# Transformer layer with differential and windowed attention and product-key experts

A Trainium2 kernel in Tile, and a series of changes to it.

The kernel computes one layer on 512 tokens: projections run as three-term matmuls on `hi`/`lo` splits and attention as single F32 matmuls, followed by a normalization, a product-key top-16 selection, an expert stage and a closing normalization. The first 192 tokens get their expert dot products from indirect gathers on the GPSIMD queue; the other 320 get them densely in a loop over 128 blocks of `u_T`. Weight tiles built by `make_g` go to `g_d` in DRAM, and a second loop over 128 blocks of `v_blk` multiplies them in and accumulates in six PSUM banks for the last three token tiles, while `acc0` collects the first tile from gathered rows. Python generators (`tk`, `gg`, `gt`) interleave the top-k, weight and gather work with the blocks. Tile tags with few slots, access-derived semaphore waits and NoSync edges from `paced` order the engines.

## The kernel

This version passes the check below.

~~~python
import math
from contextlib import ExitStack
import numpy as np
import concourse.bass as bass
import concourse.tile as tile
from concourse import mybir
from concourse.masks import make_identity
from concourse._compat import with_exitstack
F32 = mybir.dt.float32
F32R = mybir.dt.float32r
BF = mybir.dt.bfloat16
I32 = mybir.dt.int32
U32 = mybir.dt.uint32
AF = mybir.ActivationFunctionType
OP = mybir.AluOpType
AX = mybir.AxisListType
P = 128
D = 1024
S = 512
NT = S // P
KB = D // P
H = 8
K16 = 16
NKEY = 128
DT = NT - 1
TD = DT * P
TG = 16
NTG = TD // TG
EPS = 1e-5
ALPHA = 2.0 ** 0.25
LAM0 = 0.8 - 0.6 * math.exp(-0.0)
LOWEST = -3.0e38
NB = 32
GB = 8
NS = 80
GRATE = 0.54
HU = 64
T0U = P + HU
TU = S - T0U
LAST = 6
GBUF = 5
RA = 1.6
RB = 1.9
RV = 1.45
@with_exitstack
def layer(ctx: ExitStack, tc: tile.TileContext, A, out, dbg=None):
    nc = tc.nc
    dma = nc.sync.dma_start
    dbg = dbg or {}
    const = ctx.enter_context(tc.tile_pool(name="const", bufs=1))
    stream = ctx.enter_context(tc.tile_pool(name="stream", bufs=1))
    hpool = ctx.enter_context(tc.tile_pool(name="hpool", bufs=1))
    dram = ctx.enter_context(tc.tile_pool(name="dram", bufs=1, space=bass.MemoryType.DRAM))
    ident = const.tile([P, P], F32, name="ident")
    make_identity(nc, ident)
    iota = const.tile([P, P], F32, name="iota")
    mhalf = const.tile([P, 1], F32, name="mhalf")
    nc.vector.memset(mhalf, -0.5)
    modc = const.tile([P, 48], F32, name="modc")
    bada = const.tile([P, 48], F32, name="bada")
    x1_d = [dram.tile([P, D], F32, name=f"x1_d{t}") for t in range(NT)]
    h2_d = [dram.tile([P, D], F32, name=f"h2_d{t}") for t in range(2)]
    g2_d = dram.tile([1, D], F32, name="g2_d")
    a_d = [dram.tile([P, TU], F32, name=f"a_d{e}") for e in range(NS)]
    g_d = dram.tile([NTG, P, NKEY, TG], F32, name="g_d")
    pace = [None]
    def paced(ins):
        if pace[0] is not None:
            tc.add_manual_dep(ins.ins, pace[0].ins.name,
                              mybir.DependencyInfo(mybir.DependencyClass.NoSync, mybir.DependencyReason.DATA),
                              reason="spread over the blocks")
    def split(src, shape, eng_hi=None):
        hi = stream.tile(shape, F32R, name="hi", tag="hi", bufs=3)
        lo = stream.tile(shape, F32R, name="lo", tag="lo", bufs=3)
        nc.scalar.copy(hi, src)
        split.last = nc.vector.tensor_sub(lo, src, hi.bitcast(F32))
        return hi, lo
    def load_raw(src, shape):
        raw = stream.tile(shape, F32, name="raw", tag="raw", bufs=3)
        dma(raw, src)
        return raw
    def mm3(ps, lh, ll, rh, rl, first, last):
        nc.tensor.matmul(ps, lh, rh, start=first, stop=False)
        nc.tensor.matmul(ps, lh, rl, start=False, stop=False)
        nc.tensor.matmul(ps, ll, rh, start=False, stop=last)
    def rsqrt_eps(pool, src, n, scale=1.0):
        v = pool.tile([P, n], F32, name="rs_v", tag="rs_v", bufs=4)
        nc.vector.tensor_scalar(v, src, scale, EPS, op0=OP.mult, op1=OP.add)
        r = pool.tile([P, n], F32, name="rs_r", tag="rs_r", bufs=4)
        nc.gpsimd.tensor_tensor(r, v, mhalf.to_broadcast([P, n]), op=OP.pow)
        return r
    def normalize(pool, pre, half):
        st = pool.tile([P, 2, 6], F32, name="ln_st", tag="ln_st", bufs=2)
        for i in range(2):
            half(slice(i * 512, (i + 1) * 512), i)
            nc.vector.bn_stats(st[:, i, :], pre[:, i * 512:(i + 1) * 512])
        mv = pool.tile([P, 2], F32, name="ln_mv", tag="ln_mv", bufs=2)
        nc.vector.bn_aggr(mv, st)
        r = rsqrt_eps(pool, mv[:, 1:2], 1)
        nc.vector.tensor_scalar(pre, pre, mv[:, 0:1], r, op0=OP.subtract, op1=OP.mult)
    hh = hpool.tile([P, KB, S], F32R, name="hh", tag="hh")
    hl = hpool.tile([P, KB, S], F32R, name="hl", tag="hl")
    pro = ExitStack()
    psA = pro.enter_context(tc.tile_pool(name="psA", bufs=8, space=bass.MemoryType.PSUM))
    def bank(shape=None):
        t = psA.tile([P, 512], F32, name="bank", tag="bank", bufs=8)
        return t
    def row_of(pool, cols, name):
        row = pool.tile([P, D], F32, name=name, tag=name)
        for g in range(2):
            ps = bank()
            for i in range(4):
                k = g * 4 + i
                nc.tensor.matmul(ps[:, i * P:(i + 1) * P], cols[:, k:k + 1].to_broadcast([P, P]), ident,
                                 start=True, stop=True)
            nc.scalar.copy(row[:, g * 512:(g + 1) * 512], ps)
        return row
    at_stack = ExitStack()
    mixp = at_stack.enter_context(tc.tile_pool(name="mixp", bufs=1, reuse_waits="tile"))
    mh = mixp.tile([P, KB, S], F32R, name="mh")
    ml = mixp.tile([P, KB, S], F32R, name="ml")
    gp_stack = ExitStack()
    at = gp_stack.enter_context(tc.tile_pool(name="at", bufs=1, reuse_waits="tile"))
    pg = gp_stack.enter_context(tc.tile_pool(name="pg", bufs=1, reuse_waits="tile"))
    csil = pg.tile([P, D], F32, name="csil")
    dma(csil, A["c"].partition_broadcast(P))
    nc.scalar.activation(csil, csil, AF.Silu)
    dma(bada, A["b_ada"])
    scale1 = const.tile([P, KB], F32, name="scale1")
    scale2 = const.tile([P, KB], F32, name="scale2")
    def gemv(which, b):
        n = which * KB + b
        c1 = slice(n, n + 1)
        w = pg.tile([P, D], F32, name="wada", tag="wada", bufs=3)
        dma(w, A["w_adaT"][n])
        junk = pg.tile([P, D], F32, name="junk", tag="junk", bufs=1)
        paced(nc.vector.scalar_tensor_tensor(junk, w, 1.0, csil, op0=OP.mult, op1=OP.mult, accum_out=modc[:, c1]))
        if which in (1, 4):
            sc = scale1 if which == 1 else scale2
            nc.vector.tensor_scalar(sc[:, b:b + 1], modc[:, c1], bada[:, c1], 1.0, op0=OP.add, op1=OP.add)
        else:
            nc.vector.tensor_add(modc[:, c1], modc[:, c1], bada[:, c1])
    def rest_mod():
        for w in (2, 4, 3, 5):
            for b in range(KB):
                gemv(w, b)
                yield
    def cols(which):
        return modc[:, which * KB:(which + 1) * KB]
    def drain(g, n=None):
        i = 0
        while n is None or i < n:
            try:
                next(g)
            except StopIteration:
                return False
            i += 1
        return True
    rest = rest_mod()
    dvn = at.tile([P, NT, 640], F32, name="dvn")
    def proj_T(src, pool, name, tag, bufs):
        hi, lo = split(load_raw(src, [P, KB, P]), [P, KB, P])
        ps = bank()
        for k in range(KB):
            mm3(ps, hi[:, k, :], lo[:, k, :], hh[:, k, :], hl[:, k, :], k == 0, k == KB - 1)
            if k % 2:
                yield
        t = pool.tile([P, S], F32, name=name, tag=tag, bufs=bufs)
        nc.scalar.copy(t, ps)
        return t
    pe_order = ExitStack()
    pe_order.enter_context(tc.manual_schedule(engines={mybir.EngineType.PE}))
    pv = [bank() for _ in range(NT)]
    pt4 = [bank() for _ in range(4)]
    for c in range(4):
        for j in range(2):
            k = 2 * c + j
            gemv(1, k)
            gemv(0, k)
            xt = pg.tile([P, S], F32, name="xt", tag="xt", bufs=2)
            dma(xt, A["xT"][:, k, :])
            if j == 0:
                dv_hl = split(load_raw(A["w_dv"][c], [P, 2, 512]), [P, 2, 512])
                t4_hl = split(load_raw(A["w_k4"][c], [P, 2, 512]), [P, 2, 512])
            nc.vector.tensor_scalar(xt, xt, scale1[:, k:k + 1], modc[:, k:k + 1], op0=OP.mult, op1=OP.add)
            nc.scalar.copy(hh[:, k, :], xt)
            nc.vector.tensor_sub(hl[:, k, :], xt, hh[:, k, :].bitcast(F32))
            for t in range(NT):
                ts_ = slice(t * P, (t + 1) * P)
                mm3(pv[t], hh[:, k, ts_], hl[:, k, ts_], dv_hl[0][:, j, :], dv_hl[1][:, j, :], k == 0, k == KB - 1)
            for t in range(4):
                ts_ = slice(t * P, (t + 1) * P)
                mm3(pt4[t], t4_hl[0][:, j, ts_], t4_hl[1][:, j, ts_], hh[:, k, :], hl[:, k, :], k == 0, k == KB - 1)
    qk4 = []
    for t in range(4):
        q = at.tile([P, S], F32, name="qk", tag="qk", bufs=6)
        nc.scalar.copy(q, pt4[t])
        qk4.append(q)
    for t in range(NT):
        nc.scalar.copy(dvn[:, t, 0:512], pv[t])
    dma(iota, A["iota"].partition_broadcast(P))
    subg = at.tile([P, P], F32, name="subg")
    dma(subg, A["subln_g"].partition_broadcast(P))
    nc.vector.tensor_scalar_mul(subg, subg, 1.0 - LAM0)
    sink = at.tile([P, 8], F32, name="sink")
    dma(sink, A["sinks"].partition_broadcast(P))
    lv = at.tile([P, 4, 64], F32, name="lv")
    dma(lv, A["lam"].partition_broadcast(P))
    lj = at.tile([P, 64], F32, name="lj")
    ls = at.tile([P, 2], F32, name="ls")
    for i in range(2):
        nc.vector.scalar_tensor_tensor(lj, lv[:, 2 * i, :], 1.0, lv[:, 2 * i + 1, :], op0=OP.mult, op1=OP.mult,
                                       accum_out=ls[:, i:i + 1])
    nc.scalar.activation(ls, ls, AF.Exp)
    nlam = at.tile([P, 1], F32, name="nlam")
    nc.vector.scalar_tensor_tensor(nlam, ls[:, 1:2], -LAM0, ls[:, 0:1], op0=OP.add, op1=OP.subtract)
    def to_mix_T(k, m):
        ps = bank()
        for t in range(NT):
            nc.tensor.transpose(ps[:, t * P:(t + 1) * P], m[:, t, :], ident)
        nc.scalar.copy(mh[:, k, :], ps)
        nc.vector.tensor_sub(ml[:, k, :], ps, mh[:, k, :].bitcast(F32))
    def small(name, shape):
        return at.tile(shape, F32, name=name, tag=name, bufs=3)
    def diff_a(h, dq, dk):
        bias = at.tile([P, S], F32, name="dbias", tag="dbias", bufs=2)
        dma(bias, A["dbias"][h])
        mx, nmx, z, rz = (small(n, [P, 8]) for n in ("mx", "nmx", "z", "rz"))
        cc = small("cc", [P, NT])
        av = at.tile([P, 10, P], F32, name="a", tag="a", bufs=2)
        for qb in (3, 2, 1, 0):
            nk = (qb + 1) * P
            sm = []
            hs = slice(2 * qb, 2 * qb + 2)
            for m in range(2):
                j = 2 * qb + m
                rows = slice(64 * m, 64 * m + 64)
                ps = bank()
                nc.tensor.matmul(ps[:, :nk], dq[rows, qb * P:nk], dk[rows, :nk], start=True, stop=True)
                s = at.tile([P, S], F32, name="s", tag="s", bufs=4)
                pace[0] = nc.vector.tensor_tensor_reduce(s[:, :nk], ps[:, :nk], bias[:, (3 - qb) * P:], op0=OP.add, op1=OP.max,
                                               scale=0.125, scalar=LOWEST, accum_out=mx[:, j:j + 1])
                sm.append(s)
            fill()
            nc.vector.tensor_scalar_mul(nmx[:, hs], mx[:, hs], -1.0)
            for m in range(2):
                j = 2 * qb + m
                nc.scalar.activation(sm[m][:, :nk], sm[m][:, :nk], AF.Exp, bias=nmx[:, j:j + 1],
                                     accum_out=z[:, j:j + 1])
            nc.vector.reciprocal(rz[:, hs], z[:, hs])
            nc.vector.scalar_tensor_tensor(cc[:, qb:qb + 1], z[:, 2 * qb:2 * qb + 1], rz[:, 2 * qb + 1:2 * qb + 2],
                                           nlam, op0=OP.mult, op1=OP.mult)
            o0 = qb * (qb + 1) // 2
            a = av[:, o0:o0 + qb + 1, :].rearrange("p k c -> p (k c)")
            nc.vector.scalar_tensor_tensor(a, sm[1][:, :nk], cc[:, qb:qb + 1], sm[0][:, :nk],
                                           op0=OP.mult, op1=OP.add)
        return av, rz
    def diff_av(h, po, qb, aT):
        for kb in range(qb + 1):
            nc.tensor.matmul(po[:, qb * P:(qb + 1) * P], aT[:, kb * P:(kb + 1) * P],
                             dvn[:, kb, h * P:(h + 1) * P], start=(kb == 0), stop=(kb == qb))
    def diff_b(h, st):
        av, rz = st
        pend = None
        ss = small("ss", [P, NT])
        o = at.tile([P, NT, P], F32, name="o", tag="o", bufs=2)
        po = bank()
        for qb in (3, 2, 1, 0):
            nk = (qb + 1) * P
            o0 = qb * (qb + 1) // 2
            pt = bank()
            for kb in range(qb + 1):
                nc.tensor.transpose(pt[:, kb * P:(kb + 1) * P], av[:, o0 + kb, :], ident)
            aT = at.tile([P, S], F32, name="aT", tag="aT", bufs=3)
            nc.scalar.copy(aT[:, :nk], pt[:, :nk])
            fill()
            if pend:
                diff_av(h, po, *pend)
            pend = (qb, aT)
        fill()
        diff_av(h, po, *pend)
        for qb in range(NT):
            oj = at.tile([P, P], F32, name="oj", tag="oj", bufs=1)
            nc.scalar.activation(o[:, qb, :], po[:, qb * P:(qb + 1) * P], AF.Copy, scale=rz[:, 2 * qb:2 * qb + 1])
            nc.scalar.activation(oj, o[:, qb, :], AF.Square, accum_out=ss[:, qb:qb + 1])
        r = rsqrt_eps(at, ss, NT, 1.0 / P)
        for qb in range(NT):
            nc.vector.scalar_tensor_tensor(o[:, qb, :], o[:, qb, :], r[:, qb:qb + 1], subg, op0=OP.mult, op1=OP.mult)
        return h, o
    def swa_a(j, sq, sk):
        bias = at.tile([P, 2, 256], F32, name="wbias", tag="wbias", bufs=2)
        for g in range(2):
            dma(bias[:, g, :], A["wbias"][j + 4 * g])
        mx, nmx, z, rz, es = (small(n, [P, NT, 2]) for n in ("mx", "nmx", "z", "rz", "es"))
        sk2 = sink[:, j:j + 5:4]
        av = at.tile([P, NT, 2, 256], F32, name="a", tag="a", bufs=2)
        for qb in range(NT):
            k0 = max(qb - 1, 0)
            nk = (qb + 1 - k0) * P
            s = av[:, qb]
            pss = [bank() for _ in range(2)]
            for g in range(2):
                rows = slice(64 * g, 64 * g + 64)
                pg_ = pss[g][:, :nk]
                nc.tensor.matmul(pg_, sq[rows, qb * P:(qb + 1) * P], sk[rows, k0 * P:(qb + 1) * P],
                                 start=True, stop=True)
            for g in range(2):
                pg_ = pss[g][:, :nk]
                pace[0] = nc.vector.tensor_tensor_reduce(s[:, g, :nk], pg_, bias[:, g, 256 - nk:], op0=OP.add, op1=OP.max,
                                               scale=0.125, scalar=LOWEST, accum_out=mx[:, qb, g:g + 1])
            if qb % 2:
                fill()
            nc.vector.tensor_max(mx[:, qb, :], mx[:, qb, :], sk2)
            nc.vector.tensor_scalar_mul(nmx[:, qb, :], mx[:, qb, :], -1.0)
            for g in range(2):
                nc.scalar.activation(s[:, g, :nk], s[:, g, :nk], AF.Exp, bias=nmx[:, qb, g:g + 1],
                                     accum_out=z[:, qb, g:g + 1])
        nc.vector.tensor_add(es, nmx, sk2[:, None, :].to_broadcast([P, NT, 2]))
        nc.scalar.activation(es, es, AF.Exp)
        nc.vector.tensor_add(z, z, es)
        nc.vector.reciprocal(rz, z)
        return av, rz
    def swa_av(po, qb, aT):
        k0 = max(qb - 1, 0)
        nkb = qb + 1 - k0
        for g in range(2):
            for kb in range(nkb):
                c0 = qb * P + 64 * g
                nc.tensor.matmul(po[:, c0:c0 + 64], aT[:, g, kb * P:(kb + 1) * P],
                                 dvn[:, k0 + kb, 512 + 64 * g:576 + 64 * g], start=(kb == 0), stop=(kb == nkb - 1))
    def swa_b(j, st):
        av, rz = st
        pend = None
        o = at.tile([P, NT, P], F32, name="o", tag="o", bufs=2)
        po = bank()
        for qb in range(NT):
            k0 = max(qb - 1, 0)
            nkb = qb + 1 - k0
            nk = nkb * P
            pt = bank()
            for g in range(2):
                for kb in range(nkb):
                    nc.tensor.transpose(pt[:, g * 256 + kb * P:g * 256 + (kb + 1) * P],
                                        av[:, qb, g, kb * P:(kb + 1) * P], ident)
            aT = at.tile([P, 2, 256], F32, name="waT", tag="aT", bufs=3)
            nc.scalar.copy(aT[:, :, :nk], pt.rearrange("p (g c) -> p g c", g=2)[:, :, :nk])
            fill()
            if pend:
                swa_av(po, *pend)
            pend = (qb, aT)
        fill()
        swa_av(po, *pend)
        nc.vector.tensor_tensor(o.rearrange("p t (g e) -> p t g e", g=2),
                                po.rearrange("p (t g e) -> p t g e", t=NT, g=2),
                                rz[:, :, :, None].to_broadcast([P, NT, 2, 64]), op=OP.mult)
        return 4 + j, o
    proj = {0: (qk4[0], qk4[1]), 1: (qk4[2], qk4[3])}
    wo = []
    pw = {}
    def out_mm(t, ks):
        ts_ = slice(t * P, (t + 1) * P)
        if t not in pw:
            pw[t] = [bank() for _ in range(2)]
        for k in ks:
            for f in range(2):
                fs = slice(f * 512, (f + 1) * 512)
                mm3(pw[t][f], mh[:, k, ts_], ml[:, k, ts_], wo[k][0][:, fs], wo[k][1][:, fs], k == 0, k == KB - 1)
            yield
    def qk(b):
        return proj_T(A["w_inT"][b], at, "qk", "qk", 6)
    def filler():
        for u in (2, 3):
            q = yield from qk(u)
            k = yield from qk(4 + u)
            proj[u] = (q, k)
        svT = yield from proj_T(A["w_inT"][13], pg, "svT", "svT", 1)
        sk = yield from proj_T(A["w_inT"][12], at, "skp", "skp", 1)
        ps = bank()
        for t in range(NT):
            nc.tensor.transpose(ps[:, t * P:(t + 1) * P], svT[:, t * P:(t + 1) * P], ident)
        nc.scalar.copy(dvn[:, :, 512:640], ps.rearrange("p (t c) -> p t c", t=NT))
        for j in range(4):
            q = yield from qk(8 + j)
            proj[4 + j] = (q, sk)
    flow = filler()
    quota = [0.0, 0.0]
    def fill():
        quota[0] += quota[1]
        while quota[0] >= 1.0:
            quota[0] -= 1.0
            if not drain(flow, 1):
                return
    stage_a, stage_b = {}, {}
    per = (5, 5, 7, 10, 5, 4, 4, 0, 0, 0)
    for u in range(10):
        while u < 8 and u not in proj:
            drain(flow, 1)
        quota[1] = per[u] / (4.0 if u == 0 else 8.0)
        if u < 8:
            stage_a[u] = diff_a(u, *proj.pop(u)) if u < 4 else swa_a(u - 4, *proj.pop(u))
        if 0 <= u - 1 < 8:
            v = u - 1
            stage_b[v] = diff_b(v, stage_a.pop(v)) if v < 4 else swa_b(v - 4, stage_a.pop(v))
        if 0 <= u - 2:
            to_mix_T(*stage_b.pop(u - 2))
        drain(rest, 4)
    drain(flow)
    drain(rest)
    gp_stack.close()
    lt = at_stack.enter_context(tc.tile_pool(name="lt", bufs=1, reuse_waits="tile"))
    for k in range(KB):
        raw = load_raw(A["w_out"][k], [P, D])
        hi = lt.tile([P, D], F32R, name=f"wo_h{k}")
        lo = lt.tile([P, D], F32R, name=f"wo_l{k}")
        nc.scalar.copy(hi, raw)
        nc.vector.tensor_sub(lo, raw, hi.bitcast(F32))
        wo.append((hi, lo))
    ln1g = lt.tile([P, D], F32, name="ln1g")
    dma(ln1g, A["ln1_g"].partition_broadcast(P))
    ln1b = lt.tile([P, D], F32, name="ln1b")
    dma(ln1b, A["ln1_b"].partition_broadcast(P))
    lnc = lt.tile([P, 2, KB], F32, name="lnc")
    dma(lnc, A["ln1_c"])
    hs_c = lt.tile([P, 2, KB], F32, name="hs_c")
    nc.vector.tensor_mul(hs_c[:, 0], lnc[:, 0], scale2)
    nc.vector.tensor_mul(hs_c[:, 1], lnc[:, 1], scale2)
    nc.vector.tensor_add(hs_c[:, 1], hs_c[:, 1], cols(3))
    g1row = row_of(lt, cols(2), "g1row")
    h2h = hpool.tile([P, KB, S], F32R, name="h2h", tag="hh")
    h2l = hpool.tile([P, KB, S], F32R, name="h2l", tag="hl")
    def post_ln(t):
        pre = lt.tile([P, D], F32, name="pre", tag="pre", bufs=2)
        xt = lt.tile([P, D], F32, name="xin", tag="xin", bufs=2)
        dma(xt, A["x"][t])
        def half(s, i):
            nc.vector.tensor_mul(pre[:, s], pw[t][i], g1row[:, s])
            nc.vector.scalar_tensor_tensor(pre[:, s], xt[:, s], ALPHA, pre[:, s], op0=OP.mult, op1=OP.add)
        normalize(lt, pre, half)
        return pre, xt
    def post_T(t, pre):
        for g in range(2):
            ps = bank()
            for j in range(4):
                k = 4 * g + j
                nc.tensor.transpose(ps[:, j * P:(j + 1) * P], pre[:, k * P:(k + 1) * P], ident)
            hT = lt.tile([P, 4, P], F32, name="hT", tag="hT", bufs=2)
            for j in range(4):
                k = 4 * g + j
                nc.scalar.activation(hT[:, j, :], ps[:, j * P:(j + 1) * P], AF.Identity,
                                     bias=hs_c[:, 1, k:k + 1], scale=hs_c[:, 0, k:k + 1])
            d = (slice(None), slice(4 * g, 4 * g + 4), slice(t * P, (t + 1) * P))
            nc.scalar.copy(h2h[d], hT)
            nc.vector.tensor_sub(h2l[d], hT, h2h[d].bitcast(F32))
    def post_x(t, pre, x1):
        nc.vector.tensor_mul(x1, pre, ln1g)
        nc.vector.tensor_add(x1, x1, ln1b)
        dma(x1_d[t], x1)
        if "x1" in dbg:
            dma(dbg["x1"][t * P:(t + 1) * P, :], x1)
        if t == 0:
            rows2.append(row_of(lt, scale2, "sc2row"))
            rows2.append(row_of(lt, cols(3), "sh2row"))
        if t < 2:
            n = P if t == 0 else HU
            nc.vector.tensor_mul(pre[0:n], x1[0:n], rows2[0][0:n])
            nc.vector.tensor_add(pre[0:n], pre[0:n], rows2[1][0:n])
            dma(h2_d[t][0:n], pre[0:n])
        if t == 1:
            g2row = row_of(lt, cols(5), "sc2row")
            dma(g2_d, g2row[0:1, :])
    rows2 = []
    ln = {}
    drain(out_mm(0, range(KB)))
    ln[0] = post_ln(0)
    drain(out_mm(1, range(KB)))
    post_T(0, ln[0][0])
    ln[1] = post_ln(1)
    post_x(0, *ln[0])
    drain(out_mm(2, range(KB)))
    post_T(1, ln[1][0])
    post_x(1, *ln[1])
    ln[2] = post_ln(2)
    drain(out_mm(3, range(KB)))
    post_T(2, ln[2][0])
    ln[3] = post_ln(3)
    post_T(3, ln[3][0])
    pe_order.close()
    post_x(2, *ln[2])
    post_x(3, *ln[3])
    at_stack.close()
    gath = ctx.enter_context(tc.tile_pool(name="gath", bufs=1, reuse_waits="tile"))
    sel_stack = ExitStack()
    sel = sel_stack.enter_context(tc.tile_pool(name="sel", bufs=1, reuse_waits="tile"))
    vals = sel.tile([P, NT, 16, K16], F32, name="vals")
    idxs = sel.tile([P, NT, 16, K16], U32, name="idxs")
    lev = sel.tile([P, K16, K16], BF, name="lev")
    nc.vector.tensor_copy(lev, iota[:, 0:K16, None].to_broadcast([P, K16, K16]))
    def top16(src, v, ix):
        nc.vector.max(v[:, 0:8], src)
        nc.vector.max_index(ix[:, 0:8], v[:, 0:8], src)
        nc.vector.match_replace(src, v[:, 0:8], src, LOWEST)
        nc.vector.max(v[:, 8:16], src)
        nc.vector.max_index(ix[:, 8:16], v[:, 8:16], src)
    q_stack = ExitStack()
    pq = q_stack.enter_context(tc.tile_pool(name="pq", bufs=1, reuse_waits="tile"))
    skT = pq.tile([P, 16, NKEY], F32, name="skT")
    dma(skT, A["skT"])
    def scores(b, qT):
        ps = bank()
        for t in range(NT):
            nc.tensor.matmul(ps[:, t * P:(t + 1) * P], qT[:, t * P:(t + 1) * P], skT[:, b, :], start=True, stop=True)
        so = pq.tile([P, NT, NKEY], F32, name="so", tag="so", bufs=4)
        nc.scalar.copy(so.rearrange("p t n -> p (t n)"), ps)
        for t in (1, 2, 3, 0):
            top16(so[:, t, :], vals[:, t, b, :], idxs[:, t, b, :])
    early = {}
    def u_split(e):
        return split(load_raw(A["u_T"][e], [P, KB, P]), [P, KB, P])
    prev = None
    for b in range(16):
        raw = load_raw(A["w_pqT"][b], [P, KB, P])
        hi, lo = split(raw, [P, KB, P])
        ps = bank()
        for k in range(KB):
            mm3(ps, hi[:, k, :], lo[:, k, :], h2h[:, k, :], h2l[:, k, :], k == 0, k == KB - 1)
        qT = pq.tile([P, S], F32, name="qT", tag="qT", bufs=3)
        nc.scalar.copy(qT, ps)
        if b >= 14:
            early[b - 14] = u_split(b - 14)
        if prev:
            scores(*prev)
        prev = (b, qT)
    scores(*prev)
    q_stack.close()
    pro.close()
    psB_stack = ExitStack()
    psq = [psB_stack.enter_context(tc.tile_pool(name="psB", bufs=1, space=bass.MemoryType.PSUM, reuse_waits="tile")), 4, 4]
    ring_stack = ExitStack()
    ring = ring_stack.enter_context(tc.tile_pool(name="ring", bufs=1, side="right", reuse_waits="tile"))
    acts = {}
    pace_next = [pace[0]]
    def accbank():
        return psq[0].tile([P, 512], F32, name="acc", tag="acc", bufs=psq[2])
    def topk(t, pool):
        v4 = vals[:, t].rearrange("p (h two) k -> p h two k", two=2)
        ixb = sel.tile([P, H, 2, K16], BF, name="ixb", tag="ixb", bufs=1)
        nc.vector.tensor_copy(ixb, idxs[:, t].rearrange("p (h two) k -> p h two k", two=2))
        cand = sel.tile([P, H, 80], F32, name="cand", tag="cand", bufs=1)
        nc.vector.tensor_tensor(cand[:, :, 0:16], v4[:, :, 0, 0:1].to_broadcast([P, H, 16]), v4[:, :, 1, :], op=OP.add)
        nc.vector.tensor_tensor(cand[:, :, 16:72].rearrange("p h (a b) -> p h a b", b=8),
                                v4[:, :, 0, 1:8, None].to_broadcast([P, H, 7, 8]),
                                v4[:, :, 1, None, 0:8].to_broadcast([P, H, 7, 8]), op=OP.add)
        nc.vector.tensor_tensor(cand[:, :, 72:80], v4[:, :, 0, 8:16], v4[:, :, 1, 0:1].to_broadcast([P, H, 8]),
                                op=OP.add)
        yield 1.1
        tv = sel.tile([P, H, K16], F32, name="tv", tag="tv", bufs=1)
        tp = sel.tile([P, H, K16], U32, name="tp", tag="tp", bufs=1)
        for h in range(H):
            top16(cand[:, h, :], tv[:, h, :], tp[:, h, :])
            yield 0.75
        pf = sel.tile([P, H, K16], F32, name="pf", tag="pf", bufs=1)
        pu = sel.tile([P, H, K16], U32, name="pu", tag="pu", bufs=1)
        ex = sel.tile([P, H, K16], F32, name="ex", tag="ex", bufs=1)
        qf = sel.tile([P, H, K16], F32, name="qf", tag="qf", bufs=1)
        ab = sel.tile([P, 2, H, K16], BF, name="ab", tag="ab", bufs=1)
        nc.vector.tensor_copy(pf, tp)
        nc.vector.tensor_scalar(pu, pf, 8.0, 8.0, op0=OP.max, op1=OP.subtract)
        nc.vector.tensor_scalar(pu, pu, 3, None, op0=OP.logical_shift_right)
        nc.vector.tensor_copy(qf, pu)
        nc.vector.tensor_scalar(ex, pf, 72.0, 0.0, op0=OP.subtract, op1=OP.max)
        nc.vector.tensor_add(ab[:, 0], qf, ex)
        nc.vector.scalar_tensor_tensor(ex, qf, 8.0, ex, op0=OP.mult, op1=OP.add)
        nc.vector.tensor_scalar(qf, pf, 16.0, 8.0, op0=OP.is_ge, op1=OP.mult)
        nc.vector.tensor_sub(pf, pf, qf)
        nc.vector.tensor_sub(ab[:, 1], pf, ex)
        yield 1.8
        i01 = sel.tile([P, 2, H, K16], F32, name=f"i01_{t}")
        for s in range(2):
            ixx = pool.tile([P, H, K16, K16], BF, name="ixx", tag="go", bufs=2)
            nc.scalar.copy(ixx, ixb[:, :, s, :, None].to_broadcast([P, H, K16, K16]))
            eq = pool.tile([P, H, K16, K16], BF, name="eq", tag="go", bufs=2)
            nc.vector.tensor_tensor(eq, ab[:, s, :, None, :].to_broadcast([P, H, K16, K16]),
                                    lev[:, None].to_broadcast([P, H, K16, K16]), op=OP.is_equal)
            yield 1.1
            nc.vector.tensor_mul(eq, eq, ixx)
            yield 1.1
            for w in (8, 4, 2):
                nc.vector.tensor_add(eq[:, :, 0:w, :], eq[:, :, 0:w, :], eq[:, :, w:2 * w, :])
            nc.vector.tensor_add(i01[:, s], eq[:, :, 0, :], eq[:, :, 1, :])
            yield 1.4
        g = sel.tile([P, H, K16], F32, name=f"g{t}")
        nc.vector.tensor_sub(g, tv, tv[:, :, 0:1].to_broadcast([P, H, K16]))
        nc.scalar.activation(g, g, AF.Exp)
        zg = sel.tile([P, H], F32, name="zg", tag="zg", bufs=1)
        nc.vector.tensor_reduce(zg, g, axis=AX.X, op=OP.add)
        nc.vector.reciprocal(zg, zg)
        nc.vector.tensor_mul(g, g, zg[:, :, None].to_broadcast([P, H, K16]))
        yield 1.0
        return i01, g
    iota8 = sel.tile([P, P, 8], BF, name="iota8")
    nc.scalar.copy(iota8, iota[:, :, None].to_broadcast([P, P, 8]))
    def make_g(t, pool):
        i01, g = best[t]
        ps = accbank()
        nc.tensor.transpose(ps[:, 0:P], i01[:, 0].rearrange("p h k -> p (h k)"), ident)
        nc.tensor.transpose(ps[:, P:2 * P], i01[:, 1].rearrange("p h k -> p (h k)"), ident)
        nc.tensor.transpose(ps[:, 2 * P:3 * P], g.rearrange("p h k -> p (h k)"), ident)
        iT = pool.tile([P, 3, P], F32, name="iT", tag="iT", bufs=1)
        nc.scalar.copy(iT.rearrange("p a t -> p (a t)"), ps[:, :3 * P])
        iTb = pool.tile([P, P], BF, name="iTb", tag="iTb", bufs=1)
        nc.scalar.copy(iTb, ps[:, :P])
        for tg in range(P // TG):
            stage = pool.tile([P, NKEY, TG], F32, name="stage", tag="stage", bufs=2)
            for q in range(TG // 8):
                t0 = tg * TG + q * 8
                oh0 = pool.tile([P, P, 8], BF, name="oh0", tag="oh0", bufs=2)
                nc.vector.tensor_tensor(oh0, iTb[:, None, t0:t0 + 8].to_broadcast([P, P, 8]), iota8, op=OP.is_equal)
                oh1 = pool.tile([P, 8, P], F32, name="oh1", tag="oh1", bufs=2)
                nc.vector.tensor_tensor(oh1, iT[:, 1, t0:t0 + 8, None].to_broadcast([P, 8, P]),
                                        iota[:, None, :].to_broadcast([P, 8, P]), op=OP.is_equal)
                go = pool.tile([P, 8, P], F32, name="go", tag="go", bufs=2)
                for i in range(8):
                    nc.scalar.activation(go[:, i, :], oh0[:, :, i], AF.Copy, scale=iT[:, 2, t0 + i:t0 + i + 1])
                for u in range(2):
                    ps = accbank()
                    for i in range(4):
                        nc.tensor.matmul(ps[:, i * P:(i + 1) * P], oh1[:, 4 * u + i, :], go[:, 4 * u + i, :],
                                         start=True, stop=True)
                    w = q * 8 + u * 4
                    nc.scalar.copy(
                        stage[:, :, w:w + 4].rearrange("p i t -> p t i"), ps.rearrange("p (t i) -> p t i", t=4))
                if q < TG // 8 - 1:
                    yield
            dma(g_d[(t - 1) * (P // TG) + tg], stage)
            yield
    best = {}
    budget = [0.0]
    acc0 = gath.tile([P, D], F32, name="acc0")
    h2n = gath.tile([P, D], F32, name="h2n")
    w0 = gath.tile([P, P], F32, name="w0")
    weighted = []
    def numbers(t):
        i01, g = best[t]
        ef = gath.tile([P, P], F32, name="ef", tag="ef", bufs=1)
        nc.vector.scalar_tensor_tensor(ef, i01[:, 0].rearrange("p h k -> p (h k)"), float(NKEY),
                                       i01[:, 1].rearrange("p h k -> p (h k)"), op0=OP.mult, op1=OP.add)
        ei = gath.tile([P, P], I32, name=f"ei{t}")
        nc.vector.tensor_copy(ei, ef)
        return ei
    def all_topk(pool):
        for t in (1, 2, 3, 0):
            best[t] = yield from topk(t, pool)
            if t < 2:
                lists[t] = numbers(t)
                if t == 0:
                    nc.vector.tensor_copy(w0, best[0][1].rearrange("p h k -> p (h k)"))
                yield 0.5
    def all_g(pool, tk):
        for t in (2, 3):
            while t not in best:
                budget[0] -= next(tk, 0.0)
            yield from make_g(t, pool)
        while not weighted:
            yield
        yield from make_g(1, pool)
    lists = {}
    def fetch(tab, idx, j):
        b = gath.tile([P, D], F32, name="gb", tag="gb", bufs=GBUF)
        nc.gpsimd.indirect_dma_start(out=b, out_offset=None, in_=A[tab],
                                     in_offset=bass.IndirectOffsetOnAxis(ap=idx[:, j:j + 1], axis=0))
        return b
    def dot(b, acc):
        paced(nc.vector.scalar_tensor_tensor(b, b, 1.0, h2n, op0=OP.mult, op1=OP.mult, accum_out=acc))
    def gather_part():
        ei = lists[1]
        eip = gath.tile([P, HU], I32, name="eip")
        nc.vector.tensor_copy(eip[0:HU], ei[0:HU, 0:HU])
        dma(eip[HU:P], ei[0:HU, HU:P])
        for r in range(2):
            dma(h2n[r * HU:(r + 1) * HU], h2_d[1][0:HU])
        dots = gath.tile([P, HU], F32, name="dots1")
        for j in range(HU):
            dot(fetch("u_tab", eip, j), dots[:, j:j + 1])
            yield 1.25
        nc.scalar.activation(dots, dots, AF.Gelu)
        far = gath.tile([P, HU], F32, name="far")
        dma(far[0:HU], dots[HU:P])
        g = best[1][1].rearrange("p h k -> p (h k)")
        nc.vector.tensor_mul(g[0:HU, 0:HU], g[0:HU, 0:HU], dots[0:HU])
        nc.vector.tensor_mul(g[0:HU, HU:P], g[0:HU, HU:P], far[0:HU])
        weighted.append(True)
        yield 0.3
    def gather_tile():
        ei = lists[0]
        dots = gath.tile([P, P], F32, name="dots0")
        dma(h2n, h2_d[0])
        for j in range(P):
            dot(fetch("u_tab", ei, j), dots[:, j:j + 1])
            yield 1.25
        nc.scalar.activation(dots, dots, AF.Gelu)
        nc.vector.tensor_mul(w0, w0, dots)
        for j in range(P):
            b = fetch("v_tab", ei, j)
            if j == 0:
                paced(nc.vector.tensor_scalar_mul(acc0, b, w0[:, 0:1]))
            else:
                paced(nc.vector.scalar_tensor_tensor(acc0, b, w0[:, j:j + 1], acc0, op0=OP.mult, op1=OP.add))
            yield 1.2
    def gathers():
        yield from gather_part()
        while 0 not in lists:
            yield None
        yield from gather_tile()
    def pull(gen, us):
        while us > 0:
            try:
                cost = next(gen)
            except StopIteration:
                return us
            if cost is None:
                return 0.0
            us -= cost
        return us
    def u_block(e):
        hi, lo = early.pop(e) if e in early else u_split(e)
        ps = psq[0].tile([P, TU], F32, name="st", tag="st", bufs=psq[1])
        for k in range(KB):
            mm3(ps, hi[:, k, :], lo[:, k, :], h2h[:, k, T0U:], h2l[:, k, T0U:], k == 0, k == KB - 1)
        pace[0], pace_next[0] = pace_next[0], split.last
        if NB <= e < NB + NS:
            a = ring.tile([P, TU], F32, name="a_s", tag="a_s", bufs=3)
        elif e < NB:
            a = ring.tile([P, TU], F32, name="a_r", tag="a_r", bufs=NB)
        else:
            a = late[0].tile([P, TU], F32, name="a_l", tag="a_l", bufs=NKEY - NB - NS)
        nc.scalar.activation(a, ps, AF.Gelu)
        acts[e] = a
    def keep(e):
        if NB <= e < NB + NS:
            nc.scalar.dma_start(a_d[e - NB], acts[e])
            acts[e] = None
    g_stack = ExitStack()
    gp = g_stack.enter_context(tc.tile_pool(name="gp", bufs=1, reuse_waits="tile"))
    tk = all_topk(gp)
    gg = all_g(gp, tk)
    c1 = c2 = 0.0
    gt = gathers()
    late = []
    for e in range(NKEY):
        if e == NB + NS:
            pull(tk, 1e9)
            while not weighted:
                next(gt)
            drain(gg)
            g_stack.close()
            sel_stack.close()
            late.append(ctx.enter_context(tc.tile_pool(name="late", bufs=1, reuse_waits="tile")))
        u_block(e)
        keep(e)
        if e < NB + NS:
            budget[0] = pull(tk, budget[0] + (2.6 if 1 not in best else 1.6 if 2 not in best else 0.7))
        if 2 in best and e < NB + NS:
            c1 += GRATE
            while c1 >= 1.0:
                c1 -= 1.0
                drain(gg, 1)
        if 1 in lists:
            c2 = pull(gt, c2 + (RA if not weighted else RB))
    psB_stack.close()
    psq[:] = ctx.enter_context(tc.tile_pool(name="psC", bufs=1, space=bass.MemoryType.PSUM, reuse_waits="tile")), 2, 6
    v_stack = ExitStack()
    vp = v_stack.enter_context(tc.tile_pool(name="vp", bufs=1, reuse_waits="tile"))
    pacc = [[accbank() for _ in range(2)] for _ in range(DT)]
    order = list(range(NB)) + list(range(NB + NS, NKEY)) + list(range(NB, NB + NS))
    def g_load(e):
        if e // GB % 2 == 0:
            gl = vp.tile([P, NTG, GB * TG], F32, name="gl", tag="gl", bufs=1)
        else:
            gl = hpool.tile([P, NTG, GB * TG], F32, name="gl2", tag="hh")
        nc.scalar.dma_start(gl, g_d.rearrange("g p i t -> p g (i t)")[:, :, e * TG:(e + GB) * TG])
        return gl
    gls = {order[0]: g_load(order[0])}
    def v_block(n):
        e = order[n]
        gl = gls[e - e % GB]
        raw = load_raw(A["v_blk"][e], [P, D])
        if n < NKEY - 4:
            hi, lo = split(raw, [P, D])
        else:
            hi, lo = (b[:, n - NKEY + 4, :] for b in tail[1:])
            nc.scalar.copy(hi, raw)
            nc.vector.tensor_sub(lo, raw, hi.bitcast(F32))
        a = acts.pop(e)
        if a is None:
            a = vp.tile([P, TU], F32, name="a_b", tag="a_b", bufs=4)
            dma(a, a_d[e - NB])
        w = vp.tile([P, TD], F32, name="w", tag="w", bufs=2)
        i = e % GB
        nc.scalar.copy(w[:, 0:HU].rearrange("p (g t) -> p g t", t=TG), gl[:, 0:HU // TG, i * TG:(i + 1) * TG])
        nc.vector.tensor_mul(w[:, HU:].rearrange("p (g t) -> p g t", t=TG), a.rearrange("p (g t) -> p g t", t=TG),
                             gl[:, HU // TG:, i * TG:(i + 1) * TG])
        wp, nb = (vp, 4) if n < NKEY - 3 else (tail[0], 3)
        wh = wp.tile([P, TD], F32R, name="wh", tag="wh", bufs=nb)
        wl = wp.tile([P, TD], F32R, name="wl", tag="wl", bufs=nb)
        nc.scalar.copy(wh, w)
        pace[0], pace_next[0] = pace_next[0], nc.vector.tensor_sub(wl, w, wh.bitcast(F32))
        return n, hi, lo, wh, wl
    def v_mm(t, n, hi, lo, wh, wl, halves=(0, 1)):
        ts_ = slice(t * P, (t + 1) * P)
        for f in halves:
            fs = slice(f * 512, (f + 1) * 512)
            mm3(pacc[t][f], wh[:, ts_], wl[:, ts_], hi[:, fs], lo[:, fs], n == 0, n == NKEY - 1)
    c2 = 0.0
    tail = [None]
    last = []
    for n in range(NKEY):
        if n % GB == 0 and n + GB < NKEY:
            gls[order[n + GB]] = g_load(order[n + GB])
        c2 = pull(gt, c2 + RV)
        if n == NKEY - 16:
            ring_stack.close()
            fin = ctx.enter_context(tc.tile_pool(name="fin", bufs=1, side="right", reuse_waits="tile"))
            tail[0] = fin
            g2r, ln2g, ln2b = (fin.tile([P, D], F32, name=nm) for nm in ("g2r", "ln2g", "ln2b"))
            dma(g2r, g2_d[0].partition_broadcast(P))
            dma(ln2g, A["ln2_g"].partition_broadcast(P))
            dma(ln2b, A["ln2_b"].partition_broadcast(P))
            xr = [fin.tile([P, D], F32, name=f"xr{t}") for t in range(NT)]
            for t in range(NT):
                dma(xr[t], x1_d[t])
            pre = [h2n] + [fin.tile([P, D], F32, name=f"pre{t}") for t in range(DT)]
            hi4 = hpool.tile([P, 4, D], F32R, name="hi4", tag="hh")
            lo4 = hpool.tile([P, 4, D], F32R, name="lo4", tag="hl")
            tail += [hi4, lo4]
        if n == NKEY - 12:
            pull(gt, 1e9)
            def finish(t, src):
                def half(s, f):
                    nc.vector.tensor_mul(pre[t][:, s], src[f], g2r[:, s])
                    nc.vector.scalar_tensor_tensor(pre[t][:, s], xr[t][:, s], ALPHA, pre[t][:, s],
                                                   op0=OP.mult, op1=OP.add)
                normalize(vp, pre[t], half)
                for f in range(2):
                    fs = slice(f * 512, (f + 1) * 512)
                    nc.vector.tensor_mul(pre[t][:, fs], pre[t][:, fs], ln2g[:, fs])
                    nc.vector.tensor_add(pre[t][:, fs], pre[t][:, fs], ln2b[:, fs])
                    dma(out[t][:, fs], pre[t][:, fs])
            finish(0, (acc0[:, 0:512], acc0[:, 512:1024]))
        blk = v_block(n)
        if n < NKEY - LAST:
            for t in range(DT):
                v_mm(t, *blk)
        else:
            last.append(blk)
    for t in range(DT):
        for f in range(2):
            for blk in last:
                v_mm(t, *blk, halves=(f,))
        finish(t + 1, pacc[t])
    v_stack.close()
def layout(inp):
    c = np.ascontiguousarray
    x = np.asarray(inp["x"])[0]
    w_in = np.asarray(inp["w_in"])[0]
    arr = {}
    arr["x"] = c(x.reshape(NT, P, D))
    arr["xT"] = c(x.T.reshape(KB, P, S).transpose(1, 0, 2))
    arr["c"] = c(np.asarray(inp["c"])[0])
    arr["w_adaT"] = c(np.asarray(inp["w_ada"])[0].T.reshape(48, P, D))
    arr["b_ada"] = c(np.asarray(inp["b_ada"])[0].reshape(48, P).T)
    def kblk(w):
        n = w.shape[1] // P
        return c(w.reshape(KB, P, n, P).transpose(2, 1, 0, 3))
    qk = [w_in[:, 0:1024]]
    sq = w_in[:, 1536:2048].reshape(D, 2, 4, 64)
    qk.append(sq.transpose(0, 2, 1, 3).reshape(D, 512))
    qk.append(w_in[:, 2048:2304])
    arr["w_inT"] = kblk(np.concatenate(qk, axis=1))
    arr["w_dv"] = c(w_in[:, 1024:1536].reshape(4, 2, P, 512).transpose(0, 2, 1, 3))
    k4 = np.concatenate([qk[0][:, o:o + P] for o in (0, 512, P, 512 + P)], axis=1)
    arr["w_k4"] = c(k4.reshape(4, 2, P, 512).transpose(0, 2, 1, 3))
    arr["lam"] = c(np.concatenate([np.asarray(inp[k])[0] for k in ("lambda_q1", "lambda_k1", "lambda_q2", "lambda_k2")]).reshape(4, 64))
    arr["subln_g"] = c(np.asarray(inp["subln_g"])[0])
    arr["sinks"] = c(np.asarray(inp["sinks"])[0])
    w_out = np.asarray(inp["w_out"])[0]
    swa = w_out[512:].reshape(2, 4, 64, D).transpose(1, 0, 2, 3).reshape(512, D)
    arr["w_out"] = c(np.concatenate([w_out[:512], swa]).reshape(KB, P, D))
    arr["ln1_c"] = c(np.stack([np.asarray(inp[k])[0].reshape(KB, P).T for k in ("ln1_g", "ln1_b")], axis=1))
    for k in ("ln1_g", "ln1_b", "ln2_g", "ln2_b"):
        arr[k] = c(np.asarray(inp[k])[0])
    arr["w_pqT"] = kblk(np.asarray(inp["w_pq"])[0])
    arr["skT"] = c(np.asarray(inp["sub_keys"])[0].reshape(16, NKEY, P).transpose(2, 0, 1))
    u = np.asarray(inp["u_tab"])[0]
    v = np.asarray(inp["v_tab"])[0]
    arr["u_tab"] = c(u)
    arr["v_tab"] = c(v)
    arr["u_T"] = c(u.reshape(NKEY, P, KB, P).transpose(0, 3, 2, 1))
    arr["v_blk"] = c(v.reshape(NKEY, P, D))
    arr["iota"] = np.arange(P, dtype=np.float32)
    slopes = np.exp2((-8.0 * np.arange(1, 13) / 12).astype(np.float32)).astype(np.float32)
    i = np.arange(P)[:, None]
    dist = (384 + i - np.arange(S)[None, :]).astype(np.float32)
    arr["dbias"] = np.stack([np.where(dist >= 0, -s * dist, np.float32(-1e30)) * np.float32(8) for s in slopes[8:]]).astype(np.float32)
    dist = (P + i - np.arange(2 * P)[None, :]).astype(np.float32)
    ok = (dist >= 0) & (dist < 128)
    arr["wbias"] = np.stack([np.where(ok, -s * dist, np.float32(-1e30)) * np.float32(8) for s in slopes[:8]]).astype(np.float32)
    return arr
def build(arrays, dbg_shapes=None):
    import concourse.bacc as _bacc
    nc = _bacc.Bacc("TRN2", target_bir_lowering=False, num_devices=1)
    A = {n: nc.dram_tensor(n, a.shape, mybir.dt.from_np(a.dtype), kind="ExternalInput").ap()
         for n, a in arrays.items()}
    out = nc.dram_tensor("out", (NT, P, D), F32, kind="ExternalOutput").ap()
    dbg = {n: nc.dram_tensor(n, s, F32, kind="ExternalOutput").ap() for n, s in (dbg_shapes or {}).items()}
    with tile.TileContext(nc) as tc:
        layer(tc, A, out, dbg)
    return nc
def kernel(**inputs):
    from concourse.bass_utils import run_bass_kernel_spmd as _run
    arrays = layout(inputs)
    nc = build(arrays)
    r = _run(nc, [arrays], core_ids=[0])
    return r.results[0]["out"].reshape(1, S, D)
~~~

## The check

Each version is built for the chip and then run in the instruction-level simulator with its race detector on. The run must end, and the outputs must be finite and agree with the reference within bounds. A version can fail by a data race (a PSUM bank conflict among them), a semaphore race, a deadlock, NaN or inf, wrong values, a read of memory that it has not written, or a refusal by the build. The simulator fills memory that was never written with NaN and refuses most reads of bytes that still belong to an earlier tile. Tile gives a tile its slot at its first write; tiles of one tag take their slots in the order in which the code first writes them, while other ready work may be reordered; a deadlock over slots is found when the kernel is built.

## Change 1, to the kernel above

This one passes the check and is taken as given; some later changes start from it.

~~~diff
--- before.py
+++ after.py
@@ -41,7 +41,8 @@
 GBUF = 5
 RA = 1.6
 RB = 1.9
-RV = 1.45
+RV = 1.55
+GP = 6
 @with_exitstack
 def layer(ctx: ExitStack, tc: tile.TileContext, A, out, dbg=None):
     nc = tc.nc
@@ -75,10 +76,16 @@
         nc.scalar.copy(hi, src)
         split.last = nc.vector.tensor_sub(lo, src, hi.bitcast(F32))
         return hi, lo
+    queue = [None]
     def load_raw(src, shape):
         raw = stream.tile(shape, F32, name="raw", tag="raw", bufs=3)
-        dma(raw, src)
+        queue[0] = dma(raw, src)
         return raw
+    def queued(ins):
+        tc.add_manual_dep(ins.ins, queue[0].ins.name,
+                          mybir.DependencyInfo(mybir.DependencyClass.NoSync, mybir.DependencyReason.DATA),
+                          reason="behind the block's load")
+        return ins
     def mm3(ps, lh, ll, rh, rl, first, last):
         nc.tensor.matmul(ps, lh, rh, start=first, stop=False)
         nc.tensor.matmul(ps, lh, rl, start=False, stop=False)
~~~

## Change 2, to the kernel above

~~~diff
--- before.py
+++ after.py
@@ -588,7 +588,7 @@
                 nc.vector.tensor_add(eq[:, :, 0:w, :], eq[:, :, 0:w, :], eq[:, :, w:2 * w, :])
             nc.vector.tensor_add(i01[:, s], eq[:, :, 0, :], eq[:, :, 1, :])
             yield 1.4
-        g = sel.tile([P, H, K16], F32, name=f"g{t}")
+        g = sel.tile([P, H, K16], F32, name="g", tag="g", bufs=2)
         nc.vector.tensor_sub(g, tv, tv[:, :, 0:1].to_broadcast([P, H, K16]))
         nc.scalar.activation(g, g, AF.Exp)
         zg = sel.tile([P, H], F32, name="zg", tag="zg", bufs=1)
@@ -627,7 +627,7 @@
                         nc.tensor.matmul(ps[:, i * P:(i + 1) * P], oh1[:, 4 * u + i, :], go[:, 4 * u + i, :],
                                          start=True, stop=True)
                     w = q * 8 + u * 4
-                    nc.scalar.copy(
+                    (nc.scalar.copy if u == 0 else nc.vector.tensor_copy)(
                         stage[:, :, w:w + 4].rearrange("p i t -> p t i"), ps.rearrange("p (t i) -> p t i", t=4))
                 if q < TG // 8 - 1:
                     yield
~~~

The change puts the four per-tile `g` tiles under one tag with two buffers and has the vector engine do every second copy from `ps` into `stage`. Two things are to be checked: whether each `g` held in `best` has its last reader, `make_g` included, ahead of the `topk` write that reuses its slot, and whether the `g_d` store waits for both engines' writes to `stage`.

`all_topk` writes the `g` tiles in the order 1, 2, 3, 0, and two slots serve them from a free pool. Tile 1's last reader is `make_g(1, pool)`, after 2 and 3, so it keeps one slot and the others take turns in the second. `make_g` reads `g` only in the transpose at its head. The yield costs, the budgets of 2.6, 1.6 and 0.7 per block and `GRATE = 0.54` put that head for tile 2 at block 18 and tile 3's `tensor_sub(g, ...)` at block 39. Tile 3's head comes at block 48 and tile 0's write at 63, while tile 1's head comes at 78. Each reusing write follows its slot's last reader in the code and waits for it.

Each `stage` receives four copies, at `w` = 0, 4, 8 and 12: ScalarE writes 0 and 8, VectorE 4 and 12, in disjoint columns. Each copy reads its own `accbank()` tile of 512 floats, one 2 KiB bank, so the two readers stay in different banks. The `g_d` store reads the whole tile, depends on all four writes and waits on both engines.

Verdict: it passes the check.

Result: the version passed the check.

## Change 3, on top of change 1

~~~diff
--- before.py
+++ after.py
@@ -33,7 +33,7 @@
 NB = 32
 GB = 8
 NS = 80
-GRATE = 0.54
+GRATE = 0.56
 HU = 64
 T0U = P + HU
 TU = S - T0U
@@ -96,7 +96,7 @@
         r = pool.tile([P, n], F32, name="rs_r", tag="rs_r", bufs=4)
         nc.gpsimd.tensor_tensor(r, v, mhalf.to_broadcast([P, n]), op=OP.pow)
         return r
-    def normalize(pool, pre, half):
+    def normalize(pool, pre, half, raw=False):
         st = pool.tile([P, 2, 6], F32, name="ln_st", tag="ln_st", bufs=2)
         for i in range(2):
             half(slice(i * 512, (i + 1) * 512), i)
@@ -104,6 +104,8 @@
         mv = pool.tile([P, 2], F32, name="ln_mv", tag="ln_mv", bufs=2)
         nc.vector.bn_aggr(mv, st)
         r = rsqrt_eps(pool, mv[:, 1:2], 1)
+        if raw:
+            return mv, r
         nc.vector.tensor_scalar(pre, pre, mv[:, 0:1], r, op0=OP.subtract, op1=OP.mult)
     hh = hpool.tile([P, KB, S], F32R, name="hh", tag="hh")
     hl = hpool.tile([P, KB, S], F32R, name="hl", tag="hl")
@@ -638,7 +640,7 @@
                         stage[:, :, w:w + 4].rearrange("p i t -> p t i"), ps.rearrange("p (t i) -> p t i", t=4))
                 if q < TG // 8 - 1:
                     yield
-            dma(g_d[(t - 1) * (P // TG) + tg], stage)
+            nc.scalar.dma_start(g_d[(t - 1) * (P // TG) + tg], stage)
             yield
     best = {}
     budget = [0.0]
@@ -753,6 +755,19 @@
     c1 = c2 = 0.0
     gt = gathers()
     late = []
+    order = list(range(NB)) + list(range(NB + NS, NKEY)) + list(range(NB, NB + NS))
+    v_stack = ExitStack()
+    gls = {}
+    gv = g_d.rearrange("g p i t -> p g (i t)")
+    def g_piece(m, i):
+        e = order[m]
+        if i == 0:
+            if m // GB % 2 == 0:
+                gls[e] = vp.tile([P, NTG, GB * TG], F32, name="gl", tag="gl", bufs=1)
+            else:
+                gls[e] = hpool.tile([P, NTG, GB * TG], F32, name="gl2", tag="hh")
+        gs = slice(i * NTG // GP, (i + 1) * NTG // GP)
+        queued(dma(gls[e][:, gs], gv[:, gs, e * TG:(e + GB) * TG]))
     for e in range(NKEY):
         if e == NB + NS:
             pull(tk, 1e9)
@@ -762,10 +777,13 @@
             g_stack.close()
             sel_stack.close()
             late.append(ctx.enter_context(tc.tile_pool(name="late", bufs=1, reuse_waits="tile")))
+            vp = v_stack.enter_context(tc.tile_pool(name="vp", bufs=1, reuse_waits="tile"))
         u_block(e)
+        if 0 <= e - NKEY + 2 * GP + 1 < 2 * GP and (e - NKEY) % 2:
+            g_piece(0, (e - NKEY + 2 * GP + 1) // 2)
         keep(e)
         if e < NB + NS:
-            budget[0] = pull(tk, budget[0] + (2.6 if 1 not in best else 1.6 if 2 not in best else 0.7))
+            budget[0] = pull(tk, budget[0] + (2.6 if 1 not in best else 1.2 if 2 not in best else 0.7))
         if 2 in best and e < NB + NS:
             c1 += GRATE
             while c1 >= 1.0:
@@ -775,18 +793,7 @@
             c2 = pull(gt, c2 + (RA if not weighted else RB))
     psB_stack.close()
     psq[:] = ctx.enter_context(tc.tile_pool(name="psC", bufs=1, space=bass.MemoryType.PSUM, reuse_waits="tile")), 2, 6
-    v_stack = ExitStack()
-    vp = v_stack.enter_context(tc.tile_pool(name="vp", bufs=1, reuse_waits="tile"))
     pacc = [[accbank() for _ in range(2)] for _ in range(DT)]
-    order = list(range(NB)) + list(range(NB + NS, NKEY)) + list(range(NB, NB + NS))
-    def g_load(e):
-        if e // GB % 2 == 0:
-            gl = vp.tile([P, NTG, GB * TG], F32, name="gl", tag="gl", bufs=1)
-        else:
-            gl = hpool.tile([P, NTG, GB * TG], F32, name="gl2", tag="hh")
-        nc.scalar.dma_start(gl, g_d.rearrange("g p i t -> p g (i t)")[:, :, e * TG:(e + GB) * TG])
-        return gl
-    gls = {order[0]: g_load(order[0])}
     def v_block(n):
         e = order[n]
         gl = gls[e - e % GB]
@@ -800,7 +807,7 @@
         a = acts.pop(e)
         if a is None:
             a = vp.tile([P, TU], F32, name="a_b", tag="a_b", bufs=4)
-            dma(a, a_d[e - NB])
+            queued(dma(a, a_d[e - NB]))
         w = vp.tile([P, TD], F32, name="w", tag="w", bufs=2)
         i = e % GB
         nc.scalar.copy(w[:, 0:HU].rearrange("p (g t) -> p g t", t=TG), gl[:, 0:HU // TG, i * TG:(i + 1) * TG])
@@ -821,20 +828,18 @@
     tail = [None]
     last = []
     for n in range(NKEY):
-        if n % GB == 0 and n + GB < NKEY:
-            gls[order[n + GB]] = g_load(order[n + GB])
         c2 = pull(gt, c2 + RV)
         if n == NKEY - 16:
             ring_stack.close()
             fin = ctx.enter_context(tc.tile_pool(name="fin", bufs=1, side="right", reuse_waits="tile"))
             tail[0] = fin
             g2r, ln2g, ln2b = (fin.tile([P, D], F32, name=nm) for nm in ("g2r", "ln2g", "ln2b"))
-            dma(g2r, g2_d[0].partition_broadcast(P))
-            dma(ln2g, A["ln2_g"].partition_broadcast(P))
-            dma(ln2b, A["ln2_b"].partition_broadcast(P))
+            queued(dma(g2r, g2_d[0].partition_broadcast(P)))
+            queued(dma(ln2g, A["ln2_g"].partition_broadcast(P)))
+            queued(dma(ln2b, A["ln2_b"].partition_broadcast(P)))
             xr = [fin.tile([P, D], F32, name=f"xr{t}") for t in range(NT)]
             for t in range(NT):
-                dma(xr[t], x1_d[t])
+                queued(dma(xr[t], x1_d[t]))
             pre = [h2n] + [fin.tile([P, D], F32, name=f"pre{t}") for t in range(DT)]
             hi4 = hpool.tile([P, 4, D], F32R, name="hi4", tag="hh")
             lo4 = hpool.tile([P, 4, D], F32R, name="lo4", tag="hl")
@@ -846,14 +851,18 @@
                     nc.vector.tensor_mul(pre[t][:, s], src[f], g2r[:, s])
                     nc.vector.scalar_tensor_tensor(pre[t][:, s], xr[t][:, s], ALPHA, pre[t][:, s],
                                                    op0=OP.mult, op1=OP.add)
-                normalize(vp, pre[t], half)
+                mv, r = normalize(vp, pre[t], half, raw=True)
                 for f in range(2):
                     fs = slice(f * 512, (f + 1) * 512)
-                    nc.vector.tensor_mul(pre[t][:, fs], pre[t][:, fs], ln2g[:, fs])
-                    nc.vector.tensor_add(pre[t][:, fs], pre[t][:, fs], ln2b[:, fs])
+                    nc.vector.scalar_tensor_tensor(pre[t][:, fs], pre[t][:, fs], mv[:, 0:1], ln2g[:, fs],
+                                                   op0=OP.subtract, op1=OP.mult)
+                    nc.vector.scalar_tensor_tensor(pre[t][:, fs], pre[t][:, fs], r, ln2b[:, fs],
+                                                   op0=OP.mult, op1=OP.add)
                     dma(out[t][:, fs], pre[t][:, fs])
             finish(0, (acc0[:, 0:512], acc0[:, 512:1024]))
         blk = v_block(n)
+        if n % GB < GP and n - n % GB + GB < NKEY:
+            g_piece(n - n % GB + GB, n % GB)
         if n < NKEY - LAST:
             for t in range(DT):
                 v_mm(t, *blk)
~~~

The change loads `gl` and `gl2` in `GP` pieces through `g_piece`, orders those and other late loads behind the block's `raw` load with `queued`, retunes pacing, and refactors the final normalization. Two things are to be checked: whether every queued `a_b` load can issue given when `raw`, `hi4` and `gl2` release their slots, and whether all pieces land before `v_block` reads them.

`v_block(n)` calls `load_raw` first, so in `queued(dma(a, a_d[e - NB]))` the entry `queue[0]` is block n's own `raw` load. `order[127]` is 111, a block kept in `a_d`, so its `a` load stands behind the load of `raw` 127. From `n = 124` on, `hi` is a slice of `hi4`, whose tag `hh` has one slot. `g_piece(120, ...)` puts `gl2` in that slot, since 120 // 8 is 15, and blocks 120 to 127 read it.

The three `raw` slots go to blocks 124, 125 and 126, whose `nc.scalar.copy(hi, raw)` all need `hi4`. `hi4` waits for `gl2` to be released. `gl2` waits for block 127's `tensor_mul`, which needs its `a`. That load waits behind `raw` 127, and `raw` 127 waits for a slot with 3 of 3 held. The circle is closed.

The pieces cover the 24 groups in six slices of four, emitted for the first group at `e` = 115 to 125 and otherwise during the preceding eight blocks. They precede their readers, which wait on them. The build ends on the slot circle.

Verdict: it deadlocks.

Result: the version deadlocked.

~~~text
DeadlockException: Deadlock detected!
Tile hi4_14685 (needed by I-15180, InstTensorCopy from kernel.py::805) is waiting for a slot of tag 'hh' of pool 'hpool' (bufs=1); all of that tag's slots are held by gl2_14702.
Tile raw_15217 (needed by I-15218, InstDMACopy from kernel.py::82) is waiting for a slot of tag 'raw' (without tag= or offset=, a tile's tag is its name) of pool 'stream' (bufs=3); all of that tag's slots are held by raw_15178, raw_15191, raw_15204.
If the tiles on a line above must be live at the same time, raise bufs= for their tag or give some of them another tag.
  line 937, in kernel: nc = build(arrays)
  line 931, in build: with tile.TileContext(nc) as tc:
~~~

## Change 4, on top of change 1

~~~diff
--- before.py
+++ after.py
@@ -33,7 +33,7 @@
 NB = 32
 GB = 8
 NS = 80
-GRATE = 0.54
+GRATE = 0.56
 HU = 64
 T0U = P + HU
 TU = S - T0U
@@ -43,6 +43,7 @@
 RB = 1.9
 RV = 1.55
 GP = 6
+AHEAD = 3
 @with_exitstack
 def layer(ctx: ExitStack, tc: tile.TileContext, A, out, dbg=None):
     nc = tc.nc
@@ -96,7 +97,7 @@
         r = pool.tile([P, n], F32, name="rs_r", tag="rs_r", bufs=4)
         nc.gpsimd.tensor_tensor(r, v, mhalf.to_broadcast([P, n]), op=OP.pow)
         return r
-    def normalize(pool, pre, half):
+    def normalize(pool, pre, half, raw=False):
         st = pool.tile([P, 2, 6], F32, name="ln_st", tag="ln_st", bufs=2)
         for i in range(2):
             half(slice(i * 512, (i + 1) * 512), i)
@@ -104,6 +105,8 @@
         mv = pool.tile([P, 2], F32, name="ln_mv", tag="ln_mv", bufs=2)
         nc.vector.bn_aggr(mv, st)
         r = rsqrt_eps(pool, mv[:, 1:2], 1)
+        if raw:
+            return mv, r
         nc.vector.tensor_scalar(pre, pre, mv[:, 0:1], r, op0=OP.subtract, op1=OP.mult)
     hh = hpool.tile([P, KB, S], F32R, name="hh", tag="hh")
     hl = hpool.tile([P, KB, S], F32R, name="hl", tag="hl")
@@ -638,7 +641,7 @@
                         stage[:, :, w:w + 4].rearrange("p i t -> p t i"), ps.rearrange("p (t i) -> p t i", t=4))
                 if q < TG // 8 - 1:
                     yield
-            dma(g_d[(t - 1) * (P // TG) + tg], stage)
+            nc.scalar.dma_start(g_d[(t - 1) * (P // TG) + tg], stage)
             yield
     best = {}
     budget = [0.0]
@@ -753,6 +756,19 @@
     c1 = c2 = 0.0
     gt = gathers()
     late = []
+    order = list(range(NB)) + list(range(NB + NS, NKEY)) + list(range(NB, NB + NS))
+    v_stack = ExitStack()
+    gls = {}
+    gv = g_d.rearrange("g p i t -> p g (i t)")
+    def g_piece(m, i):
+        e = order[m]
+        if i == 0:
+            if m // GB % 2 == 0:
+                gls[e] = vp.tile([P, NTG, GB * TG], F32, name="gl", tag="gl", bufs=1)
+            else:
+                gls[e] = hpool.tile([P, NTG, GB * TG], F32, name="gl2", tag="hh")
+        gs = slice(i * NTG // GP, (i + 1) * NTG // GP)
+        queued(dma(gls[e][:, gs], gv[:, gs, e * TG:(e + GB) * TG]))
     for e in range(NKEY):
         if e == NB + NS:
             pull(tk, 1e9)
@@ -762,10 +778,13 @@
             g_stack.close()
             sel_stack.close()
             late.append(ctx.enter_context(tc.tile_pool(name="late", bufs=1, reuse_waits="tile")))
+            vp = v_stack.enter_context(tc.tile_pool(name="vp", bufs=1, reuse_waits="tile"))
         u_block(e)
+        if 0 <= e - NKEY + 2 * GP + 1 < 2 * GP and (e - NKEY) % 2:
+            g_piece(0, (e - NKEY + 2 * GP + 1) // 2)
         keep(e)
         if e < NB + NS:
-            budget[0] = pull(tk, budget[0] + (2.6 if 1 not in best else 1.6 if 2 not in best else 0.7))
+            budget[0] = pull(tk, budget[0] + (2.6 if 1 not in best else 1.2 if 2 not in best else 0.7))
         if 2 in best and e < NB + NS:
             c1 += GRATE
             while c1 >= 1.0:
@@ -775,18 +794,7 @@
             c2 = pull(gt, c2 + (RA if not weighted else RB))
     psB_stack.close()
     psq[:] = ctx.enter_context(tc.tile_pool(name="psC", bufs=1, space=bass.MemoryType.PSUM, reuse_waits="tile")), 2, 6
-    v_stack = ExitStack()
-    vp = v_stack.enter_context(tc.tile_pool(name="vp", bufs=1, reuse_waits="tile"))
     pacc = [[accbank() for _ in range(2)] for _ in range(DT)]
-    order = list(range(NB)) + list(range(NB + NS, NKEY)) + list(range(NB, NB + NS))
-    def g_load(e):
-        if e // GB % 2 == 0:
-            gl = vp.tile([P, NTG, GB * TG], F32, name="gl", tag="gl", bufs=1)
-        else:
-            gl = hpool.tile([P, NTG, GB * TG], F32, name="gl2", tag="hh")
-        nc.scalar.dma_start(gl, g_d.rearrange("g p i t -> p g (i t)")[:, :, e * TG:(e + GB) * TG])
-        return gl
-    gls = {order[0]: g_load(order[0])}
     def v_block(n):
         e = order[n]
         gl = gls[e - e % GB]
@@ -800,7 +808,7 @@
         a = acts.pop(e)
         if a is None:
             a = vp.tile([P, TU], F32, name="a_b", tag="a_b", bufs=4)
-            dma(a, a_d[e - NB])
+            queued(dma(a, a_d[e - NB]))
         w = vp.tile([P, TD], F32, name="w", tag="w", bufs=2)
         i = e % GB
         nc.scalar.copy(w[:, 0:HU].rearrange("p (g t) -> p g t", t=TG), gl[:, 0:HU // TG, i * TG:(i + 1) * TG])
@@ -821,20 +829,18 @@
     tail = [None]
     last = []
     for n in range(NKEY):
-        if n % GB == 0 and n + GB < NKEY:
-            gls[order[n + GB]] = g_load(order[n + GB])
         c2 = pull(gt, c2 + RV)
         if n == NKEY - 16:
             ring_stack.close()
             fin = ctx.enter_context(tc.tile_pool(name="fin", bufs=1, side="right", reuse_waits="tile"))
             tail[0] = fin
             g2r, ln2g, ln2b = (fin.tile([P, D], F32, name=nm) for nm in ("g2r", "ln2g", "ln2b"))
-            dma(g2r, g2_d[0].partition_broadcast(P))
-            dma(ln2g, A["ln2_g"].partition_broadcast(P))
-            dma(ln2b, A["ln2_b"].partition_broadcast(P))
+            queued(dma(g2r, g2_d[0].partition_broadcast(P)))
+            queued(dma(ln2g, A["ln2_g"].partition_broadcast(P)))
+            queued(dma(ln2b, A["ln2_b"].partition_broadcast(P)))
             xr = [fin.tile([P, D], F32, name=f"xr{t}") for t in range(NT)]
             for t in range(NT):
-                dma(xr[t], x1_d[t])
+                queued(dma(xr[t], x1_d[t]))
             pre = [h2n] + [fin.tile([P, D], F32, name=f"pre{t}") for t in range(DT)]
             hi4 = hpool.tile([P, 4, D], F32R, name="hi4", tag="hh")
             lo4 = hpool.tile([P, 4, D], F32R, name="lo4", tag="hl")
@@ -846,14 +852,18 @@
                     nc.vector.tensor_mul(pre[t][:, s], src[f], g2r[:, s])
                     nc.vector.scalar_tensor_tensor(pre[t][:, s], xr[t][:, s], ALPHA, pre[t][:, s],
                                                    op0=OP.mult, op1=OP.add)
-                normalize(vp, pre[t], half)
+                mv, r = normalize(vp, pre[t], half, raw=True)
                 for f in range(2):
                     fs = slice(f * 512, (f + 1) * 512)
-                    nc.vector.tensor_mul(pre[t][:, fs], pre[t][:, fs], ln2g[:, fs])
-                    nc.vector.tensor_add(pre[t][:, fs], pre[t][:, fs], ln2b[:, fs])
+                    nc.vector.scalar_tensor_tensor(pre[t][:, fs], pre[t][:, fs], mv[:, 0:1], ln2g[:, fs],
+                                                   op0=OP.subtract, op1=OP.mult)
+                    nc.vector.scalar_tensor_tensor(pre[t][:, fs], pre[t][:, fs], r, ln2b[:, fs],
+                                                   op0=OP.mult, op1=OP.add)
                     dma(out[t][:, fs], pre[t][:, fs])
             finish(0, (acc0[:, 0:512], acc0[:, 512:1024]))
         blk = v_block(n)
+        if n % GB < GP and n - n % GB + GB < NKEY:
+            g_piece(n - n % GB + GB, n % GB)
         if n < NKEY - LAST:
             for t in range(DT):
                 v_mm(t, *blk)
~~~

The change splits the `g_d` reads into `g_piece` loads, opens `vp` earlier, places late loads behind `queue[0]`, fuses the closing scale and shift, and adds a constant `AHEAD`. Two things are to be checked: whether `g_piece` reads `g_d` only after the scalar-queue `stage` stores, and whether the last blocks' `raw`, `a_b`, `gl2` and `hi4` waits form no cycle under `queued`.

`stage` is stored to `g_d` by `nc.scalar.dma_start` and `g_piece` reads it by `dma` from the sync queue. The Trainium skill's page "DMA: Bandwidth & Descriptors" says that only a completion semaphore orders such a pair. All 24 stores have been traced when `drain(gg)` at `e == 112` returns, the first piece at `e == 115`, and both access the tile `g_d`. The read therefore carries waits on the stores, and this place holds.

In the last eight blocks `gl2` of `g_piece(120, ...)` occupies the single `hh` slot, and blocks 120 to 127 read it. Blocks 124, 125 and 126 each load a `raw`, filling `bufs=3`; each releases it only after `nc.scalar.copy(hi, raw)` into `hi4`, which also needs the `hh` slot. Block 127 calls `load_raw`, which sets `queue[0]`, and then `queued(dma(a, a_d[e - NB]))` for `e` = 111.

So `hi4` needs `gl2` freed, `gl2` needs block 127's `tensor_mul`, that needs `a`, `a` needs the load of `raw` 127 ahead of it, and that load needs one of three slots whose holders all wait for `hi4`. None can move, and `AHEAD = 3` alters no edge.

Verdict: it deadlocks.

Result: the version deadlocked.

~~~text
DeadlockException: Deadlock detected!
Tile hi4_14685 (needed by I-15180, InstTensorCopy from kernel.py::806) is waiting for a slot of tag 'hh' of pool 'hpool' (bufs=1); all of that tag's slots are held by gl2_14702.
Tile raw_15217 (needed by I-15218, InstDMACopy from kernel.py::83) is waiting for a slot of tag 'raw' (without tag= or offset=, a tile's tag is its name) of pool 'stream' (bufs=3); all of that tag's slots are held by raw_15178, raw_15191, raw_15204.
If the tiles on a line above must be live at the same time, raise bufs= for their tag or give some of them another tag.
  line 938, in kernel: nc = build(arrays)
  line 932, in build: with tile.TileContext(nc) as tc:
~~~
